# A change to a kernel

A Trainium2 kernel in raw Bass. Each change is traced through the code before it is run; then its result is given, and at the end why.

## The inputs

From the reference program:

~~~python
D_MODEL = 1024
BATCH = 1
SEQ = 256
DEPTH = 2
N_EVEN = (DEPTH + 1) // 2
N_ODD = DEPTH // 2
GLA_HEADS = 4
GLA_DK = 64
GLA_DV = 128
GLA_GATE_RANK = 16
GLA_GATE_TAU = 16.0
GLA_CHUNK = 64
DSA_HEADS = 4
DSA_HEAD_DIM = 128
IDX_HEADS = 8
IDX_DIM = 64
DSA_TOPK = 256
POOL_WINDOWS = (2, 4, 8, 16)
POOL_GROUPS = 4
POOL_CH = 128
SB_HEADS = 4
SB_HEAD_DIM = 128
BLOCK_Q = 128
ROPE_THETA = 10000.0
NORM_EPS = 1e-6
D_FF = ((8 * D_MODEL + 3 * 256 - 1) // (3 * 256)) * 256
AB_SPLITS = (GLA_HEADS * GLA_DK, GLA_HEADS * GLA_DK, GLA_HEADS * GLA_DV, GLA_GATE_RANK,
             GLA_HEADS * GLA_DV,
             DSA_HEADS * DSA_HEAD_DIM, DSA_HEADS * DSA_HEAD_DIM, DSA_HEADS * DSA_HEAD_DIM,
             IDX_HEADS * IDX_DIM, IDX_DIM, IDX_HEADS)
AB_IN = sum(AB_SPLITS)
D_MIX_AB = GLA_HEADS * GLA_DV + DSA_HEADS * DSA_HEAD_DIM
CD_SPLITS = (POOL_GROUPS * POOL_CH, SB_HEADS * SB_HEAD_DIM, SB_HEADS * SB_HEAD_DIM,
             SB_HEADS * SB_HEAD_DIM)
def setup_inputs(seed=0):
    out = dict(first_inputs(seed))
    for name, value in second_inputs(seed + 1).items():
        if name != "x":
            out[name + "_2"] = value
    return out
def setup_inputs(seed=0):
    import zlib
    import numpy as np
    out = dict(_drawn_inputs(seed))
    spreads = {}
    factors = {'gla_gate_b': 8.0,
     'dsa_q_norm': 5.413,
     'dsa_k_norm': 6.76,
     'sb_q_norm': 5.036,
     'sb_k_norm': 4.875,
     'lambda_q1_2': 6.035,
     'lambda_k1_2': 5.227,
     'lambda_q2_2': 2.91,
     'attn_subln_g_2': 4.968,
     'ffn_norm_g_2': 4.506,
     'final_norm_g_2': 2.716}
    for name, (base, spread) in spreads.items():
        noise = np.random.default_rng([zlib.crc32(name.encode()), seed]).standard_normal(out[name].shape)
        drawn = base * np.exp(spread * noise) if base else spread * noise
        out[name] = __import__('jax').numpy.asarray(drawn.astype(out[name].dtype))
    for name, factor in factors.items():
        out[name] = (out[name] * factor).astype(out[name].dtype)
    return out
~~~

## The kernel

This version passes the check below. Parts that the changes do not touch are left out, as marked.

~~~python
import math
import concourse.bass as bass
from concourse import mybir
from concourse.alu_op_type import AluOpType as ALU
F32 = mybir.dt.float32
F32R = mybir.dt.float32r
I32 = mybir.dt.int32
ACT = mybir.ActivationFunctionType
AX = mybir.AxisListType.X
T = 256
M = 16
L = T + M
D = 1024
# ... lines 14 to 17 left out
SLOT = 4096
# ... lines 19 to 21 left out
E_N = 16
CAP = 2 * L // E_N
# ... lines 24 to 35 left out
]
LATER = [("rcnt", 4 * T), ("cos2", L), ("sin2", L)]
VECS = [
    ("ada_b", 96), ("mix_norm", 16), ("ffn_norm", 16), ("gla_out", 1), ("dsa_q", 1), ("dsa_k", 1),
    ("pool_scale", 4), ("sb_q", 1), ("sb_k", 1), ("mix2", 8), ("subln", 1), ("ffn2", 8),
    ("conv", 12), ("lam", 4),
]
def offsets(table):
    at, out = 0, {}
    for name, n in table:
        out[name] = (at, n)
        at += n
    return out, at
COFF, CN = offsets(CONSTS)
TAIL, REST = 432, 162
assert COFF["tri16"][0] <= TAIL
CFIRST = COFF["ident"][0]
LOFF, LN = offsets(LATER)
VOFF, VN = offsets(VECS)
NARROW, SMALL = 128, 16
LOADS = [("ada", 0, i) for i in (2, 0, 3, 1)]
LOADS += ["iq", "gqk", ("ada", 0, 4), "gv", ("ada", 0, 5), ("ada", 0, 6), "dq", ("ada", 0, 7), "dk", ("ada", 0, 8), "dv"]
LOADS += [("ada", 0, 9), "gr", ("abo", 0), ("abo", 1)]
def extra_at(layer, i):
    if layer:
        return int(i in (1, 2))
    return 2 if i in (3, 7) else int(0 < i < 11)
def ffn_loads(layer, extra):
    out, extra = [("up", layer, 0), ("up", layer, 1)], list(extra)
    for i in range(1, 11):
        out.append(("dn", layer, i - 1))
        if i < 10:
            out.append(("up", layer, i + 1))
        out += [("ada", *extra.pop(0)) for _ in range(extra_at(layer, i))]
    return out + [("dn", layer, 10)]
EXTRA = ([(0, 10), (0, 11)] + [(1, j) for j in range(10)], [(1, 10), (1, 11)])
LOADS += ffn_loads(0, EXTRA[0])
LOADS += ["sq", "sk", "su", "sv", ("cdo", 0), ("cdo", 1)]
LOADS += ffn_loads(1, EXTRA[1])
LOADS += ["q2", "k2", "v2", "cx", "cc", "cb", ("o2", 0), ("o2", 1)]
LOADS += [(x, 0, i) for i in range(3) for x in "gu"] + [("d", 0, 0)]
REFILLS = [([("d", 0, 0), ("g", 1, 0)], ("g", 0, 0)), ([("u", 1, 0), ("g", 1, 1)], ("g", 0, 1)),
           ([("u", 1, 1), ("g", 1, 2)], ("g", 0, 2)), ([("u", 1, 2)], ("d", 0, 0)), ([("g", 1, 3)], ("d", 0, 1)),
           ([("u", 1, 3)], ("d", 0, 2)), ([("d", 1, 0)], ("d", 0, 3)), ([("d", 1, 1), ("d", 1, 2)], ("g", 1, 0))]
PIECES = {x: (0, 4, 8) for _, x in REFILLS}
PIECES["g", 0, 0] = (0, 1, 2, 4, 6, 8)
# ... lines 82 to 87 stand in the diff
    LOADS += [(x, _e, i) for i in range(4) for x in "gu" if (x, _e, i) not in BESIDE]
    LOADS += [("d", _e, i) for i in range(4) if ("d", _e, i) not in BESIDE]
PAIR_FROM = 4
PAIRED = {("u", e, i): ("g", e, i) for e in range(PAIR_FROM, E_N) for i in range(4) if (e, i) != (E_N - 1, 3)}
PAIRED.update({("d", e, i + 1): ("d", e, i) for e in range(PAIR_FROM, E_N) for i in (0, 2) if e < E_N - 1})
ADAS = [x[1:] for x in LOADS if x[0] == "ada" and x[1:] >= (0, 4)]
ADA_AT = {x: n for n, x in enumerate(ADAS)}
SPLIT = ("q2", "k2", "v2", "cx", "cc", "cb")
SPLIT_UNITS = [(name, z) for name in SPLIT for z in range(4)]
SPLIT_AT = {x: n for n, x in enumerate(SPLIT_UNITS)}
NSPLIT = 6
RMS = ["mix0", "dq0", "dq1", "dk0", "dk1", "go0", "go1", "ffn0", "mix1", "sq0", "sq1", "sk0", "sk1", "ffn1", "mix2"]
RMS += ["sl0", "sl1", "sl2", "sl3", "ffn2"]
RMS_AT = {x: n for n, x in enumerate(RMS)}
HEADS = [x for x in RMS if x[:2] in ("dk", "sq", "sk")]
OUT_STATS = ["ffn0", "mix1", "ffn1", "mix2", "ffn2"]
OUT_PARTS = {"ab": (4, 5, 6, 7), "cd": (2, 3, 4, 5, 6, 7), "diff": (2, 3, 4, 5, 6, 7)}
OUT_AT = {"ab": 0, "cd": 4, "diff": 10}
MIX_AT = {"ab": 0, "cd": 8, "diff": 16}
OUT_HIGH = {"ab": 4, "cd": 4, "diff": 3}
OUT_PLACE = (0, 1, 2, 3, 2, 3)
OUT_NEXT = {("cd", 4): 4, ("cd", 5): 5, ("diff", 2): 3, ("diff", 3): 4, ("diff", 4): 5}
LOW_NEXT = {("cd", 4): 4, ("cd", 5): 5, **{("diff", c): c + 1 for c in range(5)}}
UNIT_AFTER = {"ab": 5, "cd": 3}
UNIT_HIGH, UNIT_LOW = {"ab": 6, "cd": 3}, {"ab": 6, "cd": 4}
CD_UNITS = [("sk", 1), ("sk", 2), ("sk", 3), ("su", 0), ("su", 1), ("su", 2), ("su", 3)]
CD_UNITS += [("sv", z) for z in range(4)]
CD_AT = {x: n for n, x in enumerate(CD_UNITS)}
CD_PLACES = 4
SQ = {"mix0": 0, "ffn0": 8, "mix1": 16, "ffn1": 24, "mix2": 32, "ffn2": 40}
HS = {"ffn0": 0, "mix1": 8, "ffn1": 16}
HN = {"mix0": 0, "mix1": 8}
def ffn_units():
    out = []
    for i in range(12):
        if i < 11:
            out += [("up", i, j, u) for j in range(2) for u in range(2)]
        if i:
            out += [("dn", i - 1, j, 0) for j in range(2)]
    return out
UNITS = ffn_units()
NUNIT = len(UNITS)
def sa_done(layer, part):
    return 2 * layer + part + 2
class Use:
    def __init__(self, t, full, n, taken, before, done):
        self.t, self.full, self.n, self.taken, self.before, self.done = t, full, n, taken, before, done
# ... lines 135 to 153 left out
        before = self.n_taken[i]
# ... lines 155 to 165 left out
class Slot:
    def __init__(self, t, sem, n, prev, r=None):
        self.t, self.sem, self.n, self.prev, self.left, self.r = t, sem, n, prev, None, r
# ... lines 169 to 174 left out
    def up(self):
        return self.t.rearrange("p (k u f) -> p k u f", k=KC, u=2)
class Ring:
    def __init__(self, nc):
        with nc.sbuf_tensor("RING_R", [128, RING, SLOT], F32R) as r:
            self.r = r
        self.t = nc.alloc_sbuf_tensor("RING_T", [128, RING, SLOT], F32)
        self.sems = [nc.alloc_semaphore(f"weights{i}") for i in range(RING)]
        self.slots, n, there = {}, [0] * RING, [None] * RING
        for j, key in enumerate(LOADS):
            i = (j + 1) % RING
            head = self.slots.get(PAIRED.get(key))
            if head is not None:
                assert i % 2 == 1 and LOADS[j - 1] == PAIRED[key]
                there[i] = self.slots[key] = Slot(self.t[:, i, :], head.sem, head.n, there[i], self.r[:, i, :])
                continue
            n[i] += 16 * PIECES_OF.get(key, 1)
            there[i] = self.slots[key] = Slot(self.t[:, i, :], self.sems[i], n[i], there[i], self.r[:, i, :])
    def pair(self, key):
        i = (LOADS.index(key) + 1) % RING
        return self.t[:, i:i + 2, :]
    def __getitem__(self, key):
        return self.slots[key]
class Scratch:
    def __init__(self, t):
        self.t, self.at = t, 0
    def take(self, *shape, at=None):
        n = math.prod(shape)
        o = self.at if at is None else at
        if at is None:
            self.at += n
        a = self.t[:, o:o + n]
        if len(shape) == 1:
            return a
        names = "abcd"[:len(shape)]
        spec = f"p ({' '.join(names)}) -> p {' '.join(names)}"
        return a.rearrange(spec, **{c: s for c, s in zip(names[1:], shape[1:])})
def flat(a):
    return a.rearrange("p a b -> p (a b)")
def bc(ap, *shape):
    return ap.to_broadcast([128, *shape])
SEMS = [
    "first_used", "vecs", "cols_in", "cond_in", "ones_in", "consts", "x", "pos", "narrow", "small", "gup", "later", "poolw", "ex0", "ex1", "ex2", "ex3", "ex4", "last0", "last1", "last2", "last3", "last4", "last5", "lastu0", "lastu1", "out",
    "czeros", "cols", "cond", "ada", "mod", "xr", "sa", "square", "squares", "ln", "rs", "lnsq", "hs", "hn",
    "swap", "angle", "trig", "g1one", "gate_a", "gate_d", "decay_a", "decay_d", "cosm", "rope", "qeke", "kdqd", "atzero", "score",
    "topk", "state", "nsq", "norm", "logit", "soft", "softmax", "silu_g", "mix",
# ... lines 221 to 227 stand in the diff
        sbt = nc.alloc_sbuf_tensor
        self.A, self.out = A, out
        self.sem = {n: nc.alloc_semaphore(n) for n in SEMS}
        with nc.sbuf_tensor("TAIL", [128, TAIL + SLOT], F32) as t:
            self.TAIL = t[:, TAIL:TAIL + SLOT]
        self.C = sbt("C", [128, CN], F32)
        self.GUP = sbt("GUP", [32, 256], F32)
        self.MOD = sbt("MOD", [128, 2, 48], F32)
        self.SA = sbt("SA", [128, 4, 8], F32)
        with nc.sbuf_tensor("CB_R", [128, D], F32R) as r:
            self.CBR = r
        self.CB = sbt("CB", [128, D], F32)
        self.VC = sbt("VC", [128, VN], F32)
        self.RS = sbt("RS", [128, 4, L + REST], F32)[:, :, 0:L]
        n = max(KC * (L + SMALL) + LN, SLOT)
        with nc.sbuf_tensor("HWC_R", [128, n], F32R) as r:
            self.HWCR = r
        self.HWC = sbt("HWC", [128, n], F32)
        self.H = self.HWC[:, 0:KC * L].rearrange("p (k t) -> p k t", k=KC)
        self.HX = self.H[:, :, M:L]
        self.WS = self.HWC[:, KC * L:KC * (L + SMALL)].rearrange("p (k t) -> p k t", k=KC)
        self.CL = self.HWC[:, KC * (L + SMALL):KC * (L + SMALL) + LN]
        self.X = sbt("X", [128, KC, L], F32)
        self.ring = Ring(nc)
        self.banks = Banks(nc)
        self.unit_left, self.down_at = ({}, {}), {}
        with nc.sbuf_tensor("SCR0", [128, 21440], F32) as t:
            self.ab = AbViews(Scratch(t))
        self.CC = flat(self.ab.OT[:, 2:4, :])
        self.C32, self.C8 = self.CC[:, 0:256].rearrange("p (a b) -> p a b", b=32), self.CC[:, 256:256 + KC]
        self.ffn, self.last_unit = [], []
        for i in (1, 3):
            with nc.sbuf_tensor(f"SCR{i}", [128, 2600], F32) as t:
                with nc.sbuf_tensor(f"SCQ{i}", [128, 4096 + 3 * 2048], F32):
                    with nc.sbuf_tensor(f"SCN{i}", [128, 4096], F32R) as q:
                        self.last_unit.append(q.rearrange("p (z a b) -> p z a b", a=KC, b=128))
                with nc.sbuf_tensor(f"SCF{i}", [128, 4096 + 5 * 2048 + 4504], F32R) as r:
                    self.ffn.append(FfnViews(Scratch(t), Scratch(r)))
            if i == 1:
                with nc.sbuf_tensor("SCR2", [128, 21400], F32) as t:
                    self.cd = CdViews(Scratch(t))
                with nc.sbuf_tensor("SCR2_H", [128, KC * T], F32R) as q:
                    self.cd.XH = q.rearrange("p (a b) -> p a b", b=T)
                with nc.sbuf_tensor("SCR2_A", [128, self.cd.units_at], F32):
                    with nc.sbuf_tensor("SCR2_U", [128, CD_PLACES * 1024], F32R) as q:
                        self.cd.UH = q.rearrange("p (z a b) -> p z a b", a=KC, b=128)
# ... lines 274 to 290 left out
        with nc.sbuf_tensor("SCR5", [128, 21440], F32) as t:
            self.ex = ExpertViews(Scratch(t))
        places = (*self.ex.EX, self.TAIL, self.HWC[:, 0:SLOT])
# ... lines 294 to 318 left out
    def shift(self, layer, part):
        return self.MOD[:, layer, 24 * part:24 * part + 8]
# ... lines 321 to 324 left out
    def gate(self, layer, part):
        return self.MOD[:, layer, 24 * part + 16:24 * part + 24]
class AbViews:
    def __init__(self, s):
# ... lines 329 to 347 left out
        self.S = s.take(3, 2, 128)
        self.OT = s.take(4, T)
        self.IW, self.IWR = s.take(2, 8), self.OT[:, 0, :]
        self.m8 = [s.take(8), s.take(8)]
# ... lines 352 to 408 left out
class ExpertViews:
    def __init__(self, s):
# ... lines 411 to 413 left out
        self.WK = s.take(6 + L)
        self.m8 = s.take(8)
        self.OH = s.take(3, E_N * CAP)
# ... lines 417 to 420 left out
        self.EX = [s.take(SLOT, at=s.at), s.take(SLOT, at=s.at + SLOT)]
        o = s.at + 2 * SLOT
        self.OG, self.OGT, self.Y = s.take(3, E_N * 64), s.take(8, L), s.take(2, D)
# ... lines 424 to 429 left out
        self.EX.append(s.take(SLOT, at=s.at))
        s.at += SLOT
# ... lines 432 to 500 left out
def pe_out_proj(nc, k, name, mix, n, inputs=()):
    for c in range(KC):
# ... lines 503 to 507 left out
        elif c == 0 and inputs:
# ... lines 509 to 515 left out
        if c % 4 == 3:
            w.left = (u.full, u.n)
def pe_ab(nc, k):
    pe, s, v, P, ring = nc.tensor, k.sem, k.ab, k.banks, k.ring
# ... lines 520 to 522 left out
    def ada(i, busy=4):
# ... lines 524 to 531 left out
        w.left = (u.full, u.n)
# ... lines 533 to 568 left out
    def chunk(name, j):
# ... lines 570 to 573 left out
        if j == 3:
            w.left = (u.full, u.n)
# ... lines 576 to 600 left out
    w.left = (u.full, u.n)
# ... lines 602 to 681 left out
    w.left = (u.full, u.n)
# ... lines 683 to 687 left out
        per = 512 // nk
# ... lines 689 to 716 left out
    def last_gate(half):
# ... lines 718 to 721 left out
        if half:
            ins.then_inc(u.full, 1)
            w.left = (u.full, u.n)
# ... lines 725 to 743 left out
    w.left = (bb[3].full, bb[3].n)
# ... lines 745 to 748 left out
    w.left = (u.full, u.n)
def flat8(a):
    return a.rearrange("p (a c) d -> p a (c d)", c=4)
def pe_ffn(nc, k, layer):
    pe, s, v, P = nc.tensor, k.sem, k.ffn[layer], k.banks
    name = ("ffn0", "ffn1")[layer]
    left = k.unit_left[layer]
# ... lines 756 to 763 left out
    def alone(ins, n):
        singles[0] += 1
        ins.then_inc(s["unit"], 1)
        left[n] = (s["unit"], layer * 41 + singles[0])
    def gate_up_first():
# ... lines 769 to 777 left out
        for u, (n, uh, ul) in zip(uses, units):
# ... lines 779 to 783 left out
            left[n] = (u.full, u.n)
    def gate_up(i):
        for j in range(2):
# ... lines 787 to 800 left out
            left[n] = (u.full, u.n)
    bb = []
    def down(i):
        for j in range(2):
# ... lines 805 to 815 left out
            if f < 21:
                alone(ins, n)
                k.down_at[layer, f] = left[n][1]
# ... lines 819 to 825 left out
def pe_cd(nc, k):
    pe, s, v, P, ring = nc.tensor, k.sem, k.cd, k.banks, k.ring
    def chunk(name, j, hn=None):
# ... lines 829 to 832 left out
        if j == 3:
            w.left = (u.full, u.n)
    def first():
# ... lines 836 to 849 left out
        w.left = (uses[3].full, uses[3].n)
    def by_halves(name, j):
# ... lines 852 to 861 left out
        if name == "su" and j == 3:
            w.left = (u.full, u.n)
    def rows_by_halves(i):
# ... lines 865 to 874 left out
        ring["sk"].left = w.left = (u.full, u.n)
# ... lines 876 to 893 left out
    after = k.cc("after")
# ... lines 895 to 916 left out
def pe_diff(nc, k):
    pe, s, v, P, ring = nc.tensor, k.sem, k.diff, k.banks, k.ring
# ... lines 919 to 932 left out
    def first():
# ... lines 934 to 952 left out
        ring["q2"].left = (u.full, u.n)
    def chunk(name, j):
# ... lines 955 to 963 left out
        if j == 3:
            ring[name].left = (u.full, u.n)
# ... lines 966 to 968 left out
    def rows(i):
# ... lines 970 to 980 left out
        if i == 2:
            for z in range(4):
                k.split_left[SPLIT_AT["v2", z]] = (u.full, u.n)
            ring["v2"].left = (u.full, u.n)
# ... lines 985 to 1050 left out
def pe_experts(nc, k):
    pe, s, v, P, ring = nc.tensor, k.sem, k.ex, k.banks, k.ring
    ident, ones = k.cc("ident"), k.cc("ones")
    u = pe_bank(nc, k, "router")
    pe.wait_ge(s["routed"], 1)
# ... lines 1056 to 1077 left out
    pe.wait_ge(s["sel"], 1)
# ... lines 1079 to 1091 left out
    for i, (r, m) in enumerate(TILES):
        pe.wait_ge(s["raff"], 2 * i + 2)
# ... lines 1094 to 1100 left out
    def picked():
        u = pe_bank(nc, k, "picked")
        pe.wait_ge(s["rtop"], 10)
        for i, (r, m) in enumerate(TILES):
            ins = pe.transpose(u.v(3, 16)[0:m, i, :], v.WK[0:16, 6 + r:6 + r + m], ident[0:16, 0:16])
        ins.then_inc(u.full, 1)
    def ranks():
        u = pe_bank(nc, k, "rank")
# ... lines 1109 to 1116 left out
    def first_picks():
        uses = [pe_bank(nc, k, ("picks", 0, half), takers=2) for half in range(2)]
        for i, (r, m) in enumerate(TILES):
# ... lines 1120 to 1122 left out
            pe.wait_ge(s["onehot"], i + 1)
# ... lines 1124 to 1130 left out
    def pick(e, half):
        u = pe_bank(nc, k, ("picks", e, half), takers=2)
        for i, (r, m) in enumerate(TILES):
            pe.wait_ge(s["onehot"], i + 4)
# ... lines 1135 to 1143 left out
            if q == 0:
                pe_busy(nc, k, u, 1 if (e, half) == (0, 0) else 0)
                pe.wait_ge(t.taken, t.done)
            for c in range(2):
                o = 256 * half + 128 * c
                ins = pe.transpose(u.v(2, CAP)[:, c, :], v.XT[r:r + CAP, o:o + 128], ident[r:r + CAP, r:r + CAP])
            ins.then_inc(u.full, 1)
    def back_map(g):
        u = pe_bank(nc, k, ("back", g))
        for i, (r, m) in enumerate(TILES):
            pe.wait_ge(s["og"], i + 1)
            ins = pe.transpose(u.t[0:NP, r:r + m], v.OG[0:m, i, g * 128:g * 128 + NP], ident[0:m, 0:m])
        ins.then_inc(u.full, 1)
    def gate_up(e, i):
        wg, wu = k.weight_at("g", e, i), k.weight_at("u", e, i)
        u = pe_bank(nc, k, ("egu", e, i))
        pe.wait_ge(wg.sem, wg.n)
        pieces = (e, i) == (E_N - 1, 3)
        if not pieces:
            pe.wait_ge(wu.sem, wu.n)
        if (e, i) == (0, 0):
            pe_busy(nc, k, u, 1)
        for c in range(KC):
            if (e, i) == (0, 0) and c == 1:
                turn_picks(0, 1)
            if pieces and c % 4 == 0:
                pe.wait_ge(s[f"lastu{c // 4}"], 16)
            if i == 0 and c % 2 == 0:
                t = P["turned", e, c // 2]
                pe.wait_ge(t.taken, t.done)
            xs = k.tokens_of(e, c)
            pe.matmul(u.t[0:CAP, :], xs, wg.v(KC, 512)[:, c, :], start=c == 0, stop=c == KC - 1)
            ins = pe.matmul(u.t[64:64 + CAP, :], xs, wu.v(KC, 512)[:, c, :], start=c == 0, stop=c == KC - 1)
            if c + 1 in PIECES.get(("g", e, i), ())[1:-1]:
                ins.then_inc(s["first_used"], 1)
        ins.then_inc(u.full, 1)
        wg.left = wu.left = (u.full, u.n)
    def turn_hidden(e, i):
        u = pe_bank(nc, k, ("eturn", e, i))
        t = P["egu", e, i]
        pe.wait_ge(t.taken, t.done)
        for j in range(4):
            ins = pe.transpose(u.t[:, j * CAP:(j + 1) * CAP], v.HT[:, i % 2, j * 128:(j + 1) * 128], ident[0:CAP, 0:CAP])
        ins.then_inc(u.full, 1)
    def down(e, i, u):
        w = k.weight_at("d", e, i)
# ... lines 1190 to 1195 stand in the diff
            if pieces and (i == 3 or c % 2 == 0):
                pe.wait_ge(s[f"last{c // 2 if i == 2 else 2 + c}"], 16)
            hs = v.HD[e % 2][:, 4 * i + c, :]
            first, end = i == 0 and c == 0, i == 3 and c == 3
            pe.matmul(u.t[0:CAP, :], hs, w.v(4, 1024)[:, c, 0:512], start=first, stop=end)
            ins = pe.matmul(u.t[64:64 + CAP, :], hs, w.v(4, 1024)[:, c, 512:1024], start=first, stop=end)
            if 2 * c + 2 in PIECES.get(("d", e, i), ())[1:-1]:
                ins.then_inc(s["first_used"], 1)
        if i < 3:
            ins.then_inc(s["edown"], 1)
            w.left = (s["edown"], 3 * e + i + 1)
        else:
            ins.then_inc(u.full, 1)
            w.left = (u.full, u.n)
    def combine(g):
        pe.wait_ge(P["eo", 2 * g + 1].taken, P["eo", 2 * g + 1].done)
        pe.wait_ge(P["back", g].taken, P["back", g].done)
        for c in range(KC):
            u = pe_bank(nc, k, ("comb", g, c))
            pe.matmul(u.t[:, 0:L], v.Y[0:NP, g % 2, c * 128:(c + 1) * 128], v.OGT[0:NP, g, :], start=True, stop=True).then_inc(u.full, 1)
    def turn_residual(i):
        t = P["comb", 6, KC - 1]
        pe.wait_ge(t.taken, t.done)
        for half in range(2):
            u = pe_bank(nc, k, ("fin", i, half), hold=True)
            for c in range(4):
                pe.matmul(u.t[:, c * 128:(c + 1) * 128], k.X[:, 4 * half + c, M + 128 * i:M + 128 * i + 128], ident,
                          start=c == 0, stop=False, skip_group_check=True)
    def combine_last():
        t = P["eo", E_N - 1]
        pe.wait_ge(t.taken, t.done)
        pe.wait_ge(P["back", 7].taken, P["back", 7].done)
        for i in range(2):
            for half in range(2):
                u = P["fin", i, half]
                pe.matmul(u.t[:, :], v.OGT[0:NP, 7, M + 128 * i:M + 128 * i + 128], v.Y[0:NP, 1, half * 512:half * 512 + 512],
                          start=False, stop=True, skip_group_check=True).then_inc(u.full, 1)
    first_picks()
    turn_picks(0, 0)
    for e in range(E_N):
        gate_up(e, 0)
        if 1 <= e <= 8:
            back_map(e - 1)
        if e in COMBINE_AT:
            combine(COMBINE_AT[e])
        for i in range(1, 4):
            if e == E_N - 1 and i < 3:
# ... lines 1243 to 1252 left out
        if 0 < e < E_N - 1:
            pick(e + 1, 0)
            pick(e + 1, 1)
        for i in range(1, 4):
# ... lines 1257 to 1259 left out
            if i == 2 and e < E_N - 1:
# ... lines 1261 to 1277 left out
def act_out(nc, u, dst, src, f=ACT.Copy, **kw):
    nc.scalar.wait_ge(u.full, u.n)
    nc.scalar.activation(dst, src, f, **kw).then_inc(u.taken, 1)
# ... lines 1281 to 1303 left out
def act_swap(nc, k, dst, src, rows):
    for z in range(0, 128, 2 * rows):
        nc.scalar.activation(dst[z:z + rows], src[z + rows:z + 2 * rows], ACT.Copy).then_inc(k.sem["swap"], 1)
        nc.scalar.activation(dst[z + rows:z + 2 * rows], src[z:z + rows], ACT.Copy).then_inc(k.sem["swap"], 1)
# ... lines 1308 to 1313 left out
def act_ab(nc, k, high):
# ... lines 1315 to 1401 left out
    def square(buf, src):
        act.activation(buf[0], src, ACT.Square).then_inc(s["nsq"], 1)
# ... lines 1404 to 1596 left out
def act_cd(nc, k, high):
# ... lines 1598 to 1602 left out
    def square(buf, src):
        act.activation(v.norms[buf][0], src, ACT.Square).then_inc(s["nsq"], 1)
# ... lines 1605 to 1682 left out
def act_diff(nc, k, split):
# ... lines 1684 to 1716 left out
    def swap(name, src, a):
# ... lines 1718 to 1720 left out
        act_swap(nc, k, v.SW[:, o:o + 2, :], src[:, a:a + 2, :], 32)
# ... lines 1722 to 1791 left out
def act_experts(nc, k):
# ... lines 1793 to 1797 left out
    act.wait_ge(s["rscaled"], 1)
    for i, (r, m) in enumerate(TILES):
        act.activation(v.AFF[0:m, i, :], u.v(3, 16)[0:m, i, :], ACT.Exp, bias=v.mx[0:m, i:i + 1], scale=roots[0:m, i:i + 1],
                       accum_out=v.sm[0:m, i:i + 1]).then_inc(s["rexp"] if i < 2 else u.taken, 1)
# ... lines 1802 to 1808 left out
    act_out(nc, P["affinity"], v.WK[0:16, 6:6 + L], P["affinity"].t[0:16, 0:L])
# ... lines 1810 to 1813 left out
    def gate(e, i):
# ... lines 1815 to 1819 left out
        act.activation(v.SG[:, i % 2, :], u.t[0:CAP, :], ACT.Silu).then_inc(s["esilu"], 1)
    act_table(nc, SET_SILU)
    pick(0)
    for e in range(E_N):
# ... lines 1824 to 1828 left out
        if e < E_N - 1:
# ... lines 1830 to 1837 left out
        if e == 0:
            act.wait_ge(s["yzero"], 1)
# ... lines 1840 to 1847 left out
    def root(i):
        a = v.fr[:, i, 1:2]
        act.wait_ge(s["fin_rs"], 5 * i + 1)
        act.activation(a, v.fr[:, i, 0:1], ACT.Ln, bias=k.cc("eps"), scale=1.0 / D).then_inc(s["fin_root"], 1)
        act.wait_ge(s["fin_root"], 2 * i + 1)
        act.activation(a, a, ACT.Exp, scale=-0.5).then_inc(s["fin_root"], 1)
    def final(i):
        x = v.XF[:, i, 512:1024]
        act.wait_ge(s["weighed"], 2 * i + 2)
        act.wait_ge(s["fin_rs"], 5 * i + 5)
        act.activation(x, x, ACT.Identity, scale=v.fr[:, i, 3:4]).then_inc(s["final_a"], 1)
# ... lines 1859 to 1896 left out
def dve_heads(nc, k, name, bufs, src, weight):
# ... lines 1898 to 1900 left out
    def end(z):
        m, n, x = bufs[z], f"{name}{z}", src[:, 512 * z:512 * z + 512]
# ... lines 1903 to 1909 left out
def dve_heads_refine(nc, k, name, bufs, src, weight, *half):
    s, dve = k.sem, nc.vector
    for z in half:
        n, x = f"{name}{z}", src[:, 512 * z:512 * z + 512]
# ... lines 1914 to 1928 left out
def dve_ada_sums(nc, k, n):
# ... lines 1930 to 1934 left out
    for g in range(4):
        src = w.v(4, D)[:, g, :]
        nc.vector.scalar_tensor_tensor(out=src, in0=src, scalar=1.0, in1=k.CB[:, :], op0=ALU.mult, op1=ALU.mult,
                                       accum_out=k.MOD[:, layer, 4 * i + g:4 * i + g + 1]).then_inc(k.sem["ada"], 1)
def dve_mod(nc, k, n):
# ... lines 1940 to 1943 left out
    k.ring["ada", layer, i].left = (k.sem["mod"], n + 1)
# ... lines 1945 to 1949 left out
def dve_adjusted(nc, k, layer, part):
    nc.vector.wait_ge(k.sem["mod"], max(ADA_AT[layer, 6 * part + 2], ADA_AT[layer, 6 * part + 3]) + 1)
    w = k.vv("ffn_norm" if part else "mix_norm", layer * 8, layer * 8 + 8)
    nc.vector.scalar_tensor_tensor(out=k.SA[:, 2 * layer + part, :], in0=k.MOD[:, layer, 24 * part + 8:24 * part + 16], scalar=1.0,
                                   in1=w, op0=ALU.add, op1=ALU.mult).then_inc(k.sem["sa"], 1)
    nc.vector.wait_ge(k.sem["sa"], sa_done(layer, part))
# ... lines 1956 to 2012 left out
def dve_ab(nc, k, low):
# ... lines 2014 to 2026 left out
    for i in range(4):
        p = 2.0 ** (2 - 9 * (i + 1))
        part = math.floor(rest / p) * p if i < 3 else rest
        rest -= part
        dve.wait_ge(s["angle"], 5 + i)
        dve.scalar_tensor_tensor(out=an, in0=kk, scalar=-part, in1=an, op0=ALU.mult, op1=ALU.add).then_inc(s["angle"], 1)
# ... lines 2033 to 2125 left out
    def select(i, base):
        nk, accs = 128 * (i + 1), v.acc(i)
        for r in range(8):
            dve.wait_ge(s["topk"], base + 2 * r) if base + r else None
            dve.max(v.m8[i], accs).then_inc(s["topk"], 1)
            dve.wait_ge(s["topk"], base + 2 * r + 1)
            dve.match_replace(accs, v.m8[i], accs, OUT_OF_LIST).then_inc(s["topk"], 1)
# ... lines 2133 to 2169 left out
        per = 512 // nk
# ... lines 2171 to 2197 left out
class DveLow:
    def __init__(self, nc, k, layer):
        self.nc, self.k, self.layer, self.n = nc, k, layer, 0
    def upto(self, n):
        nc, k, layer = self.nc, self.k, self.layer
        v = k.ffn[layer]
        while self.n < min(n, NUNIT):
# ... lines 2205 to 2213 left out
            w.left = (k.sem["lo"], layer * NUNIT + self.n)
# ... lines 2215 to 2292 left out
def dve_cd(nc, k, low):
# ... lines 2294 to 2333 left out
    prev = v.U
    for g in range(4):
# ... lines 2336 to 2338 left out
        p = prev[:, min(g, 1):, :]
        dve.tensor_tensor(v.W4[g][:, :, M:L], p[:, :, M:L], p[:, :, M - o:L - o], ALU.add).then_inc(s["pool"], 1)
        prev = v.W4[g]
# ... lines 2342 to 2370 left out
def dve_diff(nc, k, split):
# ... lines 2372 to 2397 left out
    def rope(name, src, j, n):
# ... lines 2399 to 2405 left out
        dve.tensor_tensor(src[:, j, :], x, v.bufs[j % 2][:, 0, 0:L], ALU.add).then_inc(s["drope"], 1)
# ... lines 2407 to 2506 left out
    dve.tensor_reduce(k.ex.SEL, groups, AX, ALU.add).then_inc(s["sel"], 1)
# ... lines 2508 to 2510 left out
def dve_experts(nc, k):
# ... lines 2512 to 2518 left out
    dve.wait_ge(s["wkzero"], 2)
    for a, b, m in ((0, 2, 128), (2, 3, TILES[2][1])):
        dve.tensor_reduce(v.mx[0:m, a:b], u.v(3, 16)[0:m, a:b, :], AX, ALU.max, negate=True).then_inc(s["rmax"], 1)
    dve_rms_end(nc, k, "ffn2", roots, v.RQ[:, 1, :], v.RQ[:, 2, :])
    dve.wait_ge(s["rs"], rms_done("ffn2"))
    dve.wait_ge(s["rmax"], 2)
    dve.tensor_tensor(v.mx, v.mx, roots, ALU.mult).then_inc(s["rscaled"], 1)
    for i, (r, m) in enumerate(TILES):
        if i < 2:
            dve.wait_ge(s["rexp"], i + 1)
        else:
            dve.wait_ge(u.taken, u.done)
        dve.reciprocal(v.sm[0:m, i:i + 1], v.sm[0:m, i:i + 1]).then_inc(s["raff"], 1)
        dve.wait_ge(s["raff"], 2 * i + 1)
        dve.tensor_scalar(v.AFF[0:m, i, :], v.AFF[0:m, i, :], v.sm[0:m, i:i + 1], None, ALU.mult).then_inc(s["raff"], 1)
    t, u, above, upto = P["not_after"], P["first_row"], v.RQ[:, 1, :], v.RQ[:, 2, :]
    junk = flat(v.hidden)
    def larger(i):
        m = TILES[i][1]
        dve.scalar_tensor_tensor(out=(v.LG, junk[:, 0:L], junk[:, L:2 * L])[i][0:m, :], in0=u.t[0:m, 0:L], scalar=v.AFF[0:m, i, 0:1], in1=not_after[0:m, 0:L], op0=ALU.is_gt,
                                 op1=ALU.mult, accum_out=above[0:m, i:i + 1]).then_inc(s["above"], 1)
    def equal(i):
# ... lines 2541 to 2544 left out
        ins.then_inc(s["above"] if i < 2 else u.taken, 1)
    def first_hot(i):
        m = TILES[i][1]
        if i < 2:
            dve.wait_ge(s["above"], 2 * i + 2)
        else:
            dve.wait_ge(s["above"], 5)
            dve.wait_ge(u.taken, u.done)
        dve.scalar_tensor_tensor(out=v.OH[0:m, i, 0:CAP], in0=k.cc("iota")[0:m, :], scalar=above[0:m, i:i + 1],
                                 in1=upto[0:m, i:i + 1].to_broadcast([m, CAP]), op0=ALU.subtract,
                                 op1=ALU.is_equal).then_inc(s["onehot"], 1)
    dve.wait_ge(u.full, u.n)
    dve.wait_ge(t.taken, t.done)
    dve.wait_ge(s["raff"], 6)
# ... lines 2559 to 2567 left out
    def top():
        u = P["affinity"]
        dve.wait_ge(u.taken, u.done)
        for n in range(5):
            if n:
                dve.wait_ge(s["rtop"], 2 * n)
            dve.max(v.m8[0:16, :], v.WK[0:16, :]).then_inc(s["rtop"], 1)
            dve.wait_ge(s["rtop"], 2 * n + 1)
            dve.match_replace(v.WK[0:16, :], v.m8[0:16, :], v.WK[0:16, :], -1.0).then_inc(s["rtop"], 1)
    def masks():
        u = P["picked"]
        dve.wait_ge(u.full, u.n)
        for i, (r, m) in enumerate(TILES):
            dve.tensor_scalar(v.MSK[0:m, i, :], u.v(3, 16)[0:m, i, :], 0.0, None, ALU.is_lt).then_inc(s["rmask"] if i < 2 else u.taken, 1)
    def weighed_by(n, part, m):
        return v.GAIN[:, n * part:n * (part + 1)].rearrange("p (a b) -> p a b", b=1).to_broadcast([128, n, m])
# ... lines 2584 to 2596 left out
    def one_hot(a, b):
        t, u = P["picked"], P["rank"]
        dve.wait_ge(u.full, u.n)
        dve.wait_ge(t.taken, t.done)
        for i, (r, m) in enumerate(TILES):
            dve.scalar_tensor_tensor(out=v.SV[0:m, i, :], in0=u.v(3, 16)[0:m, i, :], scalar=1.0, in1=v.MSK[0:m, i, :],
                                     op0=ALU.add, op1=ALU.mult).then_inc(s["rank"] if i < 2 else u.taken, 1)
            if i < 2:
                dve.wait_ge(s["rank"], i + 1)
# ... lines 2606 to 2610 left out
            dve.tensor_tensor(o, io, sv, ALU.is_equal).then_inc(s["onehot"], 1)
    pick(0)
    dve.wait_ge(s["routed"], 2)
    gather_picks(0)
    top()
    def hidden(e, i):
        u, n = P["egu", e, i], 4 * e + i
        dve.wait_ge(s["esilu"], n + 1)
# ... lines 2619 to 2637 left out
    for e in range(E_N):
# ... lines 2639 to 2643 left out
        for i in range(1, 4):
            hidden(e, i)
            if (e, i) == (0, 2):
                one_hot(1, E_N)
            turned(e, i - 1)
        turned(e, 3)
        if e < E_N - 1:
# ... lines 2651 to 2654 left out
        if e == 0:
            dve.wait_ge(s["yzero"], 1)
# ... lines 2657 to 2660 left out
    def weighed(i, half):
        u = P["fin", i, half]
        dve.wait_ge(u.taken, u.done)
        dve.tensor_tensor(v.XF[:, i, half * 512:half * 512 + 512], u.t[:, :], k.CB[:, half * 512:half * 512 + 512], ALU.mult).then_inc(s["weighed"], 1)
    def sums(i):
# ... lines 2666 to 2669 left out
        dve.tensor_tensor(f[:, 0:1], v.ss[:, i, 0:1], v.ss[:, i, 1:2], ALU.add).then_inc(s["fin_rs"], 1)
        dve.wait_ge(s["fin_rs"], n + 1)
        dve.tensor_scalar(f[:, 2:3], f[:, 0:1], 1.0 / D, EPS, ALU.mult, ALU.add).then_inc(s["fin_rs"], 1)
    def root(i):
        f, n = v.fr[:, i, :], 5 * i
        dve.wait_ge(s["fin_root"], 2 * i + 2)
        dve.tensor_tensor(f[:, 3:4], f[:, 1:2], f[:, 1:2], ALU.mult).then_inc(s["fin_rs"], 1)
        dve.wait_ge(s["fin_rs"], n + 3)
        dve.scalar_tensor_tensor(out=f[:, 2:3], in0=f[:, 2:3], scalar=-0.5, in1=f[:, 3:4], op0=ALU.mult, op1=ALU.mult).then_inc(s["fin_rs"], 1)
        dve.wait_ge(s["fin_rs"], n + 4)
        dve.scalar_tensor_tensor(out=f[:, 3:4], in0=f[:, 2:3], scalar=1.5, in1=f[:, 1:2], op0=ALU.add, op1=ALU.mult).then_inc(s["fin_rs"], 1)
    def final(i):
        x = v.XF[:, i, 0:512]
        dve.wait_ge(s["weighed"], 2 * i + 1)
        dve.wait_ge(s["fin_rs"], 5 * i + 5)
        dve.tensor_scalar(x, x, v.fr[:, i, 3:4], None, ALU.mult).then_inc(s["final_d"], 1)
    dve.wait_ge(s["fin_in"], 16)
    weighed(0, 0)
    sums(0)
    weighed(0, 1)
    weighed(1, 0)
# ... lines 2691 to 2693 left out
    weighed(1, 1)
# ... lines 2695 to 2704 left out
def pool_cos(nc, k, dst, src, cosv, sem):
    nc.gpsimd.tensor_tensor(dst, src, cosv, ALU.mult).then_inc(k.sem[sem], 1)
# ... lines 2707 to 2724 left out
    pool.tensor_tensor(v.KD, k8, v.E3, ALU.mult).then_inc(s["kdqd"], 1)
    pool.wait_ge(s["decay_a"], 4)
    pool.tensor_tensor(v.QD, q8, v.E4, ALU.mult).then_inc(s["kdqd"], 1)
    pool.memset(v.AT.rearrange("p a b c -> p (a b c)"), 0.0).then_inc(s["atzero"], 1)
    for par in range(2):
        pool.wait_ge(P["gla_o", par].full, P["gla_o", par].n)
    for z in range(2):
        pool.wait_ge(s["norm"], 1 + z)
        pool_cos(nc, k, v.cos_tmp(0, z), v.QA[:, 2 * z:2 * z + 2, :], c128, "cosm")
    for z in range(2):
        pool.wait_ge(s["norm"], 3 + z)
        pool_cos(nc, k, v.cos_tmp(1, z), v.KA[:, 2 * z:2 * z + 2, :], c128, "cosm")
def pool_cd(nc, k):
    pool, s, v, P = nc.gpsimd, k.sem, k.cd, k.banks
    pool.wait_ge(P["rms", "mix1"].full, P["rms", "mix1"].n)
    pool.memset(v.U[:, :, 0:M], 0.0).then_inc(s["uzero"], 1)
    for x in v.W4:
        pool.memset(x[:, :, 0:M], 0.0).then_inc(s["pzero"], 1)
def pool_diff(nc, k):
    pool, s, v, P = nc.gpsimd, k.sem, k.diff, k.banks
    pool.wait_ge(s["rooted"], 1)
    for n, (name, src) in enumerate((("q2", v.Q), ("k2", v.K))):
        for j in range(4):
            pool.wait_ge(P[name, j].taken, P[name, j].done)
            if 4 * n + j >= 2:
                pool.wait_ge(s["drope"], 2 * (4 * n + j - 1))
            pool_cos(nc, k, v.bufs[j % 2][:, 0, 0:L], src[:, j, :], k.COSR, "dcos")
    pool.memset(v.U[:, :, :], 0.0).then_inc(s["czero"], 1)
    pool.wait_ge(s["small"], 16)
    pool.wait_ge(s["vecs"], 16)
    gain = k.vv("ffn2")
    pool.tensor_tensor(k.WS, k.WS, gain.rearrange("p (c a) -> p c a", a=1).to_broadcast([128, KC, SMALL]), ALU.mult).then_inc(s["routed"], 1)
    pool.tensor_copy(k.ex.GAIN, gain).then_inc(s["routed"], 1)
def pool_experts(nc, k):
    pool, s, v, P = nc.gpsimd, k.sem, k.ex, k.banks
    pool.wait_ge(P["rms", "ffn2"].full, P["rms", "ffn2"].n)
    pool.memset(v.WK[0:16, 0:6], 2.0).then_inc(s["wkzero"], 1)
    pool.memset(v.mx, 0.0).then_inc(s["wkzero"], 1)
    u = P["egu", 0, 3]
    pool.wait_ge(u.full, u.n)
    pool.memset(v.Y[32:64, :, :], 0.0).then_inc(s["yzero"], 1)
    pool.wait_ge(s["yzero"], 1)
    pool.memset(v.OG.rearrange("p a b -> p (a b)"), 0.0).then_inc(s["ogzero"], 1)
    pool.wait_ge(s["onehot"], 6)
    pool.wait_ge(s["ogzero"], 1)
    for i, (r, m) in enumerate(TILES):
# ... lines 2771 to 2776 stand in the diff
    pool_diff(nc, k)
    pool_experts(nc, k)
def sp_weight(nc, k, key, src):
    w = k.ring[key]
    if w.prev is not None:
        nc.sync.wait_ge(*w.prev.left)
    nc.sync.dma_start(w.t[:, 0:src.shape[1]], src).then_inc(w.sem, 16)
def sync_program(nc, k):
    sp, s, A, P = nc.sync, k.sem, k.A, k.banks
    def ada(layer, *tiles):
        for i in tiles:
            sp_weight(nc, k, ("ada", layer, i), A["ada_w"][layer, i])
    def ffn(layer):
        for key in ffn_loads(layer, EXTRA[layer]):
            kind, _, i = key
            if kind == "ada":
                ada(key[1], i)
            else:
                sp_weight(nc, k, key, A["ffn_w1" if kind == "up" else "ffn_w2"][layer, i])
    sp.dma_start(k.C8, A["c_cols"]).then_inc(s["cols_in"], 16)
    sp.dma_start(k.ab.POS, A["pos"].broadcast_to([128, T])).then_inc(s["pos"], 16)
    sp.dma_start(k.C[:, 0:CFIRST], A["consts"][:, 0:CFIRST]).then_inc(s["ones_in"], 16)
    sp.dma_start(k.X[:, :, :], A["xt"].rearrange("p (k t) -> p k t", k=KC)).then_inc(s["x"], 16)
    ada(0, 2)
    sp.dma_start(k.VC[:, 0:VN], A["vecs"]).then_inc(s["vecs"], 16)
    ada(0, 0)
    sp.dma_start(k.ab.WN, A["narrow"].rearrange("p (k t) -> p k t", k=KC)).then_inc(s["narrow"], 16)
    ada(0, 3, 1)
    sp.dma_start(k.GUP[:, :], A["gup"]).then_inc(s["gup"], 16)
    w_in = A["ab_w_in"]
    sp.dma_start(k.C[:, CFIRST:CN], A["consts"][:, CFIRST:CN]).then_inc(s["consts"], 16)
    sp_weight(nc, k, "iq", w_in[0])
    sp_weight(nc, k, "gqk", w_in[1])
    sp.dma_start(k.CB[:, :], A["c"].broadcast_to([128, D])).then_inc(s["cond_in"], 16)
    ada(0, 4)
    sp_weight(nc, k, "gv", w_in[2])
    sp.dma_start(k.CL[:, :], A["later"]).then_inc(s["later"], 16)
    sp.dma_start(k.WS[:, :, :], A["small"].rearrange("p (k t) -> p k t", k=KC)).then_inc(s["small"], 16)
    ada(0, 5, 6)
    sp_weight(nc, k, "dq", w_in[3])
    ada(0, 7)
    sp_weight(nc, k, "dk", w_in[4])
    ada(0, 8)
    sp_weight(nc, k, "dv", w_in[5])
    ada(0, 9)
    sp_weight(nc, k, "gr", w_in[6])
    for i in range(2):
        sp_weight(nc, k, ("abo", i), A["ab_w_out"][i])
    ffn(0)
    sp_weight(nc, k, "sq", A["cd_w_in"][0])
    sp_weight(nc, k, "sk", A["cd_w_in"][1])
    sp_weight(nc, k, "su", A["cd_w_in"][2])
    sp_weight(nc, k, "sv", A["cd_w_in"][3])
    for i in range(2):
        sp_weight(nc, k, ("cdo", i), A["cd_w_out"][i])
    u = P["rms", "mix1"]
    sp.wait_ge(u.full, u.n)
    sp.dma_start(k.cd.PW, A["pool_w"].rearrange("g c d -> c g d")).then_inc(s["poolw"], 16)
    ffn(1)
    for i, key in enumerate(("q2", "k2", "v2", "cx", "cc", "cb")):
        sp_weight(nc, k, key, A["w_in_2"][i])
    for i in range(2):
        sp_weight(nc, k, ("o2", i), A["w_out_2"][i])
    def part(x, e, i):
        if x == "d":
            return A["w_down_2"][e, i // 2][:, SLOT * (i % 2):SLOT * (i % 2 + 1)]
        return A["w_gate_up_2"][e, i][:, SLOT * (x == "u"):SLOT * (x == "u") + SLOT]
    for i in range(2):
        for x in "gu":
            sp_weight(nc, k, (x, 0, i), part(x, 0, i))
    def beside(n, *waits):
        (x, e, i), w = list(k.first.items())[n]
        for y in waits:
            sp.wait_ge(*y)
        sp.dma_start(w.t, part(x, e, i)).then_inc(w.sem, 16)
    out = [(P["diff", "out", c].full, P["diff", "out", c].n) for c in range(KC)]
    def quarter(x, i):
        w, c = k.ring[x, 0, 2], i if x == "g" else 4 + i
        sp.wait_ge(*out[c])
        sp.dma_start(w.t[:, 1024 * i:1024 * i + 1024], part(x, 0, 2)[:, 1024 * i:1024 * i + 1024]).then_inc(w.sem, 16)
# ... lines 2857 to 2863 left out
        quarter("u", i)
    beside(3, out[7], (s["routed"], 2))
    u = P["rms", "ffn2"]
    beside(4, (u.full, u.n))
    used = 0
    for tiles, left in REFILLS:
        for a, b in zip(PIECES[left], PIECES[left][1:]):
            used += b < KC
            for x, e, i in tiles:
                w = k.weight_at(x, e, i)
                if b < KC:
                    sp.wait_ge(s["first_used"], used)
                else:
                    sp.wait_ge(*w.prev.left)
                o, p = SLOT // KC * a, SLOT // KC * b
                sp.dma_start(w.t[:, o:p], part(x, e, i)[:, o:p]).then_inc(w.sem, 16)
    def beside_ring(x, e, i):
        w = k.weight_at(x, e, i)
        sp.wait_ge(*w.prev.left)
        sp.dma_start(w.t, part(x, e, i)).then_inc(w.sem, 16)
    def pair_ring(x, e, i):
        head, tail = k.ring[x, e, i], k.ring[("u", e, i) if x == "g" else ("d", e, i + 1)]
        sp.wait_ge(*head.prev.left)
        sp.wait_ge(*tail.prev.left)
        src = A["w_gate_up_2"][e, i] if x == "g" else A["w_down_2"][e, i // 2]
        sp.dma_start(flat(k.ring.pair((x, e, i))), src).then_inc(head.sem, 16)
    heads = set(PAIRED.values())
    for e in range(E_N):
        if e:
            for i in range(4):
                for x in "gu":
                    if (x, e, i) in heads:
                        pair_ring(x, e, i)
                    elif (x, e, i) in PAIRED:
                        continue
                    elif (x, e, i) not in PIECES_OF and (x, e, i) != ("u", E_N - 1, 3):
                        beside_ring(x, e, i)
        if e == 5:
            sp.wait_ge(*k.first["g", 3, 0].left)
            sp.dma_start(k.CB[:, :], A["fin"].broadcast_to([128, D])).then_inc(s["fin_in"], 16)
        if e == E_N - 1:
            w = k.ring["u", e, 3]
            sp.wait_ge(*w.prev.left)
            for c in range(2):
                a, b = 2 * D * c, 2 * D * (c + 1)
                sp.dma_start(w.t[:, a:b], part("u", e, 3)[:, a:b]).then_inc(s[f"lastu{c}"], 16)
# ... lines 2910 to 2915 stand in the diff
        w = k.ring["d", E_N - 1, i]
        sp.wait_ge(*w.prev.left)
        for c in range(n):
            a, b = SLOT // n * c, SLOT // n * (c + 1)
            sp.dma_start(w.t[:, a:b], part("d", E_N - 1, i)[:, a:b]).then_inc(s[f"last{first + c}"], 16)
    od, XF = k.out.rearrange("(i t) f -> t i f", t=128), k.ex.XF
    for i in range(2):
        sp.wait_ge(s["final_d"], i + 1)
        sp.dma_start(od[:, i, 0:512], XF[:, i, 0:512]).then_inc(s["out"], 16)
        sp.wait_ge(s["final_a"], i + 1)
        sp.dma_start(od[:, i, 512:1024], XF[:, i, 512:1024]).then_inc(s["out"], 16)
    sp.wait_ge(s["out"], 64)
def build(nc, A, out):
    k = Kit(nc, A, out)
    tensor_program(nc, k)
    scalar_program(nc, k)
    vector_program(nc, k)
    gpsimd_program(nc, k)
    sync_program(nc, k)
def constants(names):
    import numpy as np
    f = np.float32
    p = np.arange(128)
    c = {}
    c["ident"] = np.eye(128, dtype=f)
    c["ones"] = np.ones((128, 128), f)
    same = (p[:, None] // 64) == (p[None, :] // 64)
    tri = (same & (p[:, None] <= p[None, :])).astype(f)
    c["tri"], c["tri16"], c["tmask"] = tri, tri / f(16.0), tri
    c["after"] = (p[:, None] > p[None, :]).astype(f)
    c["before"] = (p[:, None] < p[None, :]).astype(f)
    c["smask"] = (p[:, None] < p[None, :]).astype(f)
    cm = np.zeros((128, 256), f)
    cm[:, 128:] = np.where(p[None, :] <= p[:, None], 0.0, NEG)
    c["cmask"] = cm
    inv64 = f(10000.0) ** (-np.arange(64, dtype=f) / f(64))
    inv32 = f(10000.0) ** (-np.arange(32, dtype=f) / f(32))
    sign = [np.where(p % n < n // 2, f(-1.0), f(1.0)) for n in (128, 64)]
    c["inv"] = np.stack([sign[0] * inv64[p % 64], sign[1] * inv32[p % 32]], 1).astype(f)
    c["eps"] = np.full((128, 1), EPS, f)
    c["one"] = np.ones((128, 1), f)
    t = np.arange(T, dtype=f)
    rc = np.stack([f(1.0) / np.minimum(t + 1, f(w)) for w in (2, 4, 8, 16)]).astype(f)
    c["rcnt"] = np.broadcast_to(rc.reshape(1, -1), (128, 4 * T))
    ang = np.arange(L, dtype=f)[None, :] * inv32[p % 32][:, None]
# ... lines 2961 to 2963 left out
def kernel(**inputs):
# ... lines 2965 to 2975 left out
    def units(a):
        return a.reshape(-1, 128, KC, 4, 128).swapaxes(2, 3).reshape(-1, 128, SLOT)
# ... lines 2978 to 2980 left out
    def halves(a):
        a = a.reshape(2, KC, 128, 2, 11, 256)
        return a.transpose(0, 4, 2, 1, 3, 5).reshape(2, 11, 128, SLOT)
# ... lines 2984 to 2997 left out
    ada = g["ada_w"].reshape(2, D, 12, 4, 128).transpose(0, 2, 4, 3, 1).reshape(2, 12, 128, SLOT).copy()
    ada[0, 0:4] = columns(g["ada_w"][0], range(0, 2048, 512))
    arrays = {
# ... lines 3001 to 3007 left out
        "c": g["c"], "c_cols": cols(g["c"]), "fin": g["final_norm_g_2"].reshape(1, D), "ada_w": ada,
# ... lines 3009 to 3014 left out
        "w_down_2": rows(g["w_down_2"][0], 4).reshape(E_N, 2, 2, 128, SLOT).swapaxes(2, 3).reshape(E_N, 2, 128, 2 * SLOT),
# ... lines 3016 to 3027 left out
~~~

## The check

Each version is built for the chip and then run in the instruction-level simulator with its race detector on. The run must end, and the outputs must be finite and agree with the reference within bounds. A version can fail by a data race, a semaphore race, a deadlock, NaN or inf, wrong values, a read of memory that it has not written, or a refusal by the build. The simulator fills memory that was never written with NaN and refuses most reads of bytes that still belong to an earlier tile.

## Change 1, to the kernel above

~~~diff
--- before.py
+++ after.py
@@ -82,6 +82,7 @@
 PIECES["d", 0, 0] = (0, 2, 4, 8)
 PIECES_OF = {y: len(PIECES[x]) - 1 for tiles, x in REFILLS for y in tiles}
 PIECES_OF.update({("g", 0, 2): 4, ("u", 0, 2): 4})
+SHARED = ("d", E_N - 1, 1)
 BESIDE = {("g", 1, 3): 3, ("u", 1, 3): 2, ("d", 1, 0): 4}
 BESIDE.update({("g", 2, 1): 3, ("u", 2, 1): 2, ("g", 2, 2): 4, ("g", 3, 0): 3, ("u", 3, 0): 2, ("g", 3, 1): 4})
 for _e in range(1, E_N):
@@ -221,7 +222,7 @@
     "mixhi", "mixlo", "outhi", "outlo", "rawhi", "rawlo", "rawrow", "hh", "hl", "hi", "lo", "unit", "silu", "hidhi", "hid",
     "xa", "xhi", "xlo", "cdhi", "cdlo", "sqb", "uzero", "sabs", "sexp", "lsig", "stick", "pzero", "pool",
     "split_hi", "split_lo", "dhh", "dhl", "rooted", "rooted_t", "cxs", "lam_d", "dcos", "drope", "amax", "asoft", "osq", "osub", "onorm", "czero", "conv",
-    "routed", "sel", "wkzero", "rscaled", "rmax", "rexp", "raff", "rtop", "rmask", "rank", "above", "onehot", "ogzero", "og", "yzero", "esilu", "edown", "fin_in", "fin_rs", "fin_root", "weighed", "final_d", "final_a",
+    "routed", "sel", "wkzero", "rscaled", "rmax", "rexp", "raff", "rtop", "rmask", "rank", "above", "spare", "shared", "onehot", "ogzero", "og", "yzero", "esilu", "edown", "fin_in", "fin_rs", "fin_root", "weighed", "final_d", "final_a",
 ]
 class Kit:
     def __init__(self, nc, A, out):
@@ -1190,6 +1191,8 @@
         pieces = e == E_N - 1 and i >= 2
         if not pieces:
             pe.wait_ge(w.sem, w.n)
+        if ("d", e, i) == SHARED:
+            pe.wait_ge(s["shared"], 64)
         t = P["eturn", e, i]
         pe.wait_ge(t.taken, t.done)
         for c in range(4):
@@ -2771,6 +2774,11 @@
         o = v.OH[0:m, i, :].rearrange("p (e s) -> p e s", s=CAP)
         af = v.AFF[0:m, i, :].rearrange("p (e a) -> p e a", a=1).to_broadcast([m, E_N, CAP])
         pool.tensor_tensor(v.OG[0:m, i, :].rearrange("p (e s) -> p e s", s=64)[:, :, 0:CAP], o, af, ALU.mult).then_inc(s["og"], 1)
+    w, src = k.ring[SHARED], k.A["w_down_2"][SHARED[1], 0][:, SLOT:2 * SLOT]
+    pool.wait_ge(*w.prev.left)
+    for r in range(96, 100):
+        pool.dma_start(v.m8[0:8, :], k.A["c_cols"][0:8, :]).then_inc(s["spare"], 16)
+        pool.dma_start(w.t[r:128:4, :], src[r:128:4, :]).then_inc(s["shared"], 16)
 def gpsimd_program(nc, k):
     pool_ab(nc, k)
     pool_cd(nc, k)
@@ -2910,6 +2918,10 @@
         for i in range(4):
             if ("d", e, i) in heads:
                 pair_ring("d", e, i)
+            elif ("d", e, i) == SHARED:
+                w = k.ring[SHARED]
+                sp.wait_ge(*w.prev.left)
+                sp.dma_start(w.t[0:96, :], part("d", e, i)[0:96, :]).then_inc(w.sem, 16)
             elif e and (e < E_N - 1 or i < 2) and ("d", e, i) not in PIECES_OF and ("d", e, i) not in PAIRED:
                 beside_ring("d", e, i)
     for i, n, first in ((2, 2, 0), (3, 4, 2)):
~~~

### Trace

1. The hunks, in diff order.
   - Hunk 1 adds `SHARED = ("d", 15, 1)`, a weight key.
   - Hunk 2 adds the semaphores `spare` and `shared`.
   - Hunk 3 adds `pe.wait_ge(s["shared"], 64)` in `down(15, 1)`.
   - Hunk 4 appends to `pool_experts` a wait on `w.prev.left` and then eight DMAs: four into `v.m8[0:8, :]` (increments on `spare`) and four into strided partitions of the SHARED ring slot (increments on `shared`).
   - Hunk 5 makes SP load only partitions 0 to 95 of that slot, on `w.sem`.

2. Does the key take the new SP branch, and only that one? `PAIRED` admits "d" keys only for `e < E_N - 1`, so ("d", 15, 1) is neither a head nor a tail. At e=15, i=0 goes to `beside_ring`. At i=1 the new `elif` matches. i=2 and 3 match neither branch and are loaded after the loop. The key is not in the printed `BESIDE` entries, so the `LOADS` line for `_e` = 15 includes it and `k.ring[SHARED]` exists. The REFILLS tiles are of experts 0 and 1, so `PIECES_OF` gives it one piece. `n[i]` grows by 16, SP's single DMA adds 16, and `pe.wait_ge(w.sem, w.n)` is met exactly.

3. Is every row of the slot written? SP writes rows 0 to 95. Pool at r=96 writes 96, 100, ..., 124. At r=97 it writes 97, ..., 125, at r=98 it writes 98, ..., 126, and at r=99 it writes 99, ..., 127. That is 8 rows each and 32 in all, disjoint from one another and from SP's rows. The slot is complete, and SP and Pool do not overlap.

4. Are the source bytes the same as before? `part("d", 15, 1)` gives `A["w_down_2"][15, 0][:, SLOT:2*SLOT]`. The new `src` is `k.A["w_down_2"][15, 0][:, SLOT:2 * SLOT]`. The array has shape (16, 2, 128, 8192), so `src` is [128, 4096] and `src[96:128:4, :]` is [8, 4096], the shape of `w.t[96:128:4, :]`. Both sides are fp32, so there is no cast. The partition stride of 4 is in dim 0 of a DMA pattern, which is where the Trainium skill's DMA page takes the partition from. Later dims stay inside a row.

5. Could Pool overwrite a tile that is still being read? `pool.wait_ge(*w.prev.left)` is the same wait that SP makes. The `left` value used here is assigned while `tensor_program` is traced, and `build` calls that before `gpsimd_program`, so the value is not None. It is a PE completion increment after the previous occupant's last matmul, and that PE stream had already waited for the previous occupant's load. Both writers follow it.

6. Does PE see Pool's rows? The four `shared` increments total 64, and the wait is for 64. No subset of three complete DMAs, nor any partial set, reaches 64. The semaphore is used nowhere else. The wait precedes the first matmul on the slot, so all four transfers have landed. This closes the semaphore question for `shared`. `spare` is incremented to 64 and nothing ever waits on it, so no wait on it can be met by the wrong increment.

7. Can the streams lock? Pool's tail waits only for an earlier PE event. PE's earlier work needs `og` and `yzero` from Pool, both issued before the new block. SP's branch waits for the same `prev.left`. Nothing follows the Pool block in `pool_experts`, and that is the last call of `gpsimd_program`. No cycle appears.

8. Semaphore budget: the printed `SEMS` list comes to about 134 names with the two new ones. Eight PSUM banks with a full and a taken semaphore each, plus the ring's, would leave the total below the 256 on the core, of which some are reserved.

9. The dummy destination: `self.m8 = s.take(8)` is [128, 8], so `v.m8[0:8, :]` is [8, 8] fp32. `c_cols` is the source already loaded whole into `k.C8`, which is `256:256 + KC`, 8 columns wide. `c_cols[0:8, :]` is [8, 8]. The shapes agree, and the source is an input tensor.

10. Does a DVE access to `m8` collide with these DMAs? `top()` writes `v.m8[0:16, :]` with `max` and reads it with `match_replace`. The last `match_replace` brings `rtop` to 10. PE's `picked()` waits for `rtop` 10, and `one_hot` waits for `rank.full` and `picked.taken` before its `onehot` increments. Counts 1 to 3 come from `first_hot` and counts 4 to 6 from `one_hot(1, E_N)`. Pool waited for `onehot` 6 before building OG, so DVE's uses of `m8` are finished. Whether another view in the left-out lines of `ExpertViews` aliases these bytes later is not visible and is left aside.

11. Do the four dummy transfers collide with one another? By hand, the Pool queue issues:
    - r=96: DMA into `m8[0:8, :]`, `spare` += 16; then the slot DMA.
    - r=97: DMA into `m8[0:8, :]`, `spare` += 16; then the slot DMA.
    - r=98 and r=99: the same again.

    Each one writes the same 8 partitions × 32 bytes. Between the first and the second stands no `pool.wait_ge(s["spare"], 16)`, and there is no wait on `shared` either. The only wait is the `prev.left` one, ahead of the loop. The destination does not depend on r.

12. Could the common queue supply the order? The Trainium skill's DMA page says that two DMAs through the same engine are not ordered in their writes, that nothing orders DMAs across the 16 engines, and that the completion semaphore is the ordering an author has. The page also says that a SWDGE copy with k < 16 takes k consecutive engines from a moving cursor. Successive dummies may even fall on the same engines. Write completion is still not guaranteed in order there. The interposed slot DMA is itself asynchronous and adds no wait. The second dummy's write is therefore unordered with the first's, and likewise the third and fourth.

13. Do equal values excuse it? All four copy the same `c_cols` rows, so the final bytes of `m8` are harmless and the output would stay correct. A race detector judges accesses and their ordering, not values. These are write/write overlaps on the same SBUF bytes.

14. Weighing: the split weight load is complete, sourced correctly, guarded by the old tile's `left` and by 16 plus 64 on the PE side. Wrong values, hang and unwritten reads have no support in the printed lines. What remains is the repeated unguarded write of `m8[0:8, :]` by four DMAs in flight, present on every schedule because no wait exists at all. The forecast is a data race reported at the second dummy DMA. The remaining doubt is whether the detector treats one Pool queue as ordered.

Verdict before the run: it fails with a data race (chance of passing: 32 in 100).

### Result

The version failed with a data race.

~~~text
RaceCondition: Single-core race (core 0)
WRITE(SCR5) without proper synchronization with prior op WRITE(SCR5) that updates spare to 16, but this WRITE only waited on spare >= 0. Both are SDMA packets (numbered per (queue, engine) ring, over the whole run, in the order their producers registered them): prior is packets on SWDGE queue 0 (qPoolDynamic) engines 0,1,2,3,4,5,6,7 (#0 on engine 0); current is packets on SWDGE queue 0 (qPoolDynamic) engines 0,1,2,3,4,5,6,7 (#2 on engine 0): same ring (engine 0), but no packet from #0 up to (not including) #2 carries DMB or WB, and a bit on the later packet itself orders nothing before it. Rem [cut]
Prior Instruction I-13561 :  PL DMACopy wait:S[full4]>=67 out=[dt.float32@SCR5_set+700:[[21440, 8], [1, 8]]] in=[dt.float32@in_c_cols_set:[[8, 8], [1, 8]]] queue=qPoolDynamic mode=Copy oob_is_err=True cce_op=AluOpType.bypass single_packet=False ant_dge_precooked=False  update:S[spare]+=16
Current Instruction I-13563 :  PL DMACopy out=[dt.float32@SCR5_set+700:[[21440, 8], [1, 8]]] in=[dt.float32@in_c_cols_set:[[8, 8], [1, 8]]] queue=qPoolDynamic mode=Copy oob_is_err=True cce_op=AluOpType.bypass single_packet=False ant_dge_precooked=False  update:S[spare]+=16
~~~

## Trying a fix

Step 11 found it. The prior write is the r=96 copy into `m8` (SCR5 offset 700, 8 partitions by 8), `spare` to 16; the current one is the r=97 copy, whose `spare >= 0` means no wait. Packets #0 and #2 share engine 0's ring, which does not order these two writes. Later copies need waits too.

~~~diff
--- before.py
+++ after.py
@@ -2780,4 +2780,5 @@
         pool.dma_start(v.m8[0:8, :], k.A["c_cols"][0:8, :]).then_inc(s["spare"], 16)
         pool.dma_start(w.t[r:128:4, :], src[r:128:4, :]).then_inc(s["shared"], 16)
+        pool.wait_ge(s["spare"], 16 * (r - 95))
 def gpsimd_program(nc, k):
     pool_ab(nc, k)
~~~

The waits are for 16, 32, 48 and 64, each the full total issued so far, so every copy into `m8` lands before the next is issued and no later increment can fill a count. The slot transfers stay disjoint and the tensor side still needs `shared` at 64. Nothing is waited on that comes later, so no deadlock appears. The remaining risk is a left-out view over `m8` or a second fault that the first race hid. Chance of passing: 88 in 100.

The patched version passed the check.

The pass confirms that ordering the four `m8` copies removes the race and that no hidden second fault fails this check; the patched version was not run on a chip. The patch cures the fault and keeps the change's transfers. It gives up the overlap of the small copies, and each later slot copy is issued behind the wait too. The last wait, for 64, adds more order than needed: no access to `m8` is printed after it.

## Why change 1 failed

The deciding rule is in the Trainium skill's DMA page: a shared queue or engine does not order two DMA writes, and the order that an author has is the wait on the first one's completion semaphore. Before the change, the printed `m8` accesses of this phase were those of `top()`. The first `max` waits for `P["affinity"]`, every later access is held by `rtop`, and no printed DMA wrote there.

A chip would not be harmed as far as the printed code shows. All four writes carry the same bytes, and no printed line reads `m8` afterwards. Only the checker objects (chip: not run).

The trace in hindsight. The forecast before the run was right. Steps 11 and 12 decided it and hold, and the engines in the message confirm step 12's guess that successive small copies may share engines. Recounted: 4 × 8 rows are 32, `shared` reaches 64, and the printed names come to 134. Step 8's total rests on the left-out `Banks` and on `RING`, and step 10 leaves hidden aliases of `m8` open. The result settles step 14's doubt: one Pool queue does not count as order between two writes. It also bears out step 13, that the check compares accesses, not values.

To carry over. When a loop of DMAs is added, check whether any two of their destinations overlap; a destination that does not move with the loop index always does. Before the later of two overlapping writes is issued, the earlier one must be known complete to its issuer, for example by a wait, its own or one that reaches it through another engine, for the full completion count of the earlier one, because neither a shared queue nor equal data orders the writes.
